# A change to a kernel

A Trainium2 kernel in raw Bass for eight cores. Each change is traced through the code before it is run; then its result is given, and at the end why.

## The inputs

From the reference program:

~~~python
D_MODEL = 1024
BATCH = 8
SEQ = 2048
DEPTH = 2
DEC_BATCH = 128
DEC_SEQ = 8
PAST_LEN = 16384
D_MIX = D_MODEL
D_A = D_MIX // 2
A_HEADS = 8
A_HEAD_DIM = D_A // A_HEADS
CHUNK = 128
D_B = D_MIX // 4
CONV_B = 31
D_C = D_MIX - D_A - D_B
CONV_C = 3
D_IN = 2 * D_A + 2 * D_B + 3 * D_C
D_FF = 4 * D_MODEL
EPS = 1e-6
def setup_inputs(seed: int = 0) -> dict:
    key = jax.random.key(seed)
    ks = jax.random.split(key, 24)
    nrm = lambda k, shp, sc: jax.random.normal(k, shp, jnp.float32) * sc
    return {
        "x_prompt": nrm(ks[0], (BATCH, SEQ, D_MODEL), 1.0),
        "x_sample": nrm(ks[1], (DEC_BATCH, DEC_SEQ, D_MODEL), 1.0),
        "state_conv_b": nrm(ks[2], (DEPTH, DEC_BATCH, CONV_B - 1, D_B), 0.5),
        "state_conv_c": nrm(ks[3], (DEPTH, DEC_BATCH, CONV_C - 1, D_C), 0.5),
        "norm1_g": 1.0 + nrm(ks[4], (DEPTH, D_MODEL), 0.02),
        "w_in": nrm(ks[5], (DEPTH, D_MODEL, D_IN), D_MODEL ** -0.5),
        "a_ln_g": 1.0 + nrm(ks[6], (DEPTH, D_A), 0.02),
        "a_ln_b": nrm(ks[7], (DEPTH, D_A), 0.02),
        "a_ws": nrm(ks[8], (DEPTH, A_HEADS, CHUNK, CHUNK), CHUNK ** -0.5),
        "a_bias": 1.0 + nrm(ks[9], (DEPTH, A_HEADS, CHUNK), 0.02),
        "b_conv_w": nrm(ks[10], (DEPTH, CONV_B, D_B), CONV_B ** -0.5),
        "b_conv_b": nrm(ks[11], (DEPTH, D_B), 0.02),
        "b_ln_g": 1.0 + nrm(ks[12], (DEPTH, D_B), 0.02),
        "b_ln_b": nrm(ks[13], (DEPTH, D_B), 0.02),
        "c_conv_w": nrm(ks[14], (DEPTH, CONV_C, D_C), CONV_C ** -0.5),
        "w_out": nrm(ks[15], (DEPTH, D_MIX, D_MODEL), D_MIX ** -0.5),
        "norm2_g": 1.0 + nrm(ks[16], (DEPTH, D_MODEL), 0.02),
        "w_ff1": nrm(ks[17], (DEPTH, D_MODEL, D_FF), D_MODEL ** -0.5),
        "w_ff2": nrm(ks[18], (DEPTH, D_FF, D_MODEL), D_FF ** -0.5),
        "norm_f_g": 1.0 + nrm(ks[19], (D_MODEL,), 0.02),
    }
~~~

## The kernel

This version passes the check below. Parts that the changes do not touch are left out, as marked.

~~~python
import numpy as np
from contextlib import ExitStack
import concourse.bass as bass
import concourse.mybir as mybir
from concourse.bass_utils import run_bass_kernel_spmd
F32 = mybir.dt.float32
BF16 = mybir.dt.bfloat16
AF = mybir.ActivationFunctionType
ALU = mybir.AluOpType
D = 1024
DA = 512
DB = 256
DC = 256
DIN = 2304
DFF = 4096
L = 2
TP = 2048
TS = 128
T = TP + TS
NQ = 16
EPS = 1e-6
NCORES = 8
NM = 18
PIECES = [(0, 0, 2), (0, 2, 4), (0, 6, 6), (0, 12, 5), (1, 0, 6), (1, 6, 6), (1, 12, 5)]
NK = len(PIECES)
FLY = [p[0] for p in PIECES]
FT0 = [p[1] for p in PIECES]
NTF = [p[2] for p in PIECES]
NBLK = 4
POS = ["A3", "A4", "N2", "A5", "A6", "A7", "A8", "A9", "B", "N1", "A1", "A2", "K", "C1", "C2", "D"]
WEIGHT = [2, 2, 2, 2, 2, 2, 2, 2, 2, 2, 2, 2, 4, 4, 3, 2]
WINDOW = [((1, "A6"), (3, "A8")), ((3, "A9"), (6, "A8")), ((6, "A9"), (9, "A8")), ((9, "A9"), (12, "A8")), ((12, "A9"), (15, "A8")),
          ((15, "A9"), (18, "N2"))]
WCOL = [(1280, 256), (1024, 256), (1792, 256), (2048, 256), (512, 512), (0, 512), (1536, 256)]
def ly(m):
    return m // 9
def isamp(m):
    return m % 9 == 8
def nt(m):
    return 1 if isamp(m) else 2
def TI(m):
    return 17 * (m // 9) + 2 * (m % 9)
def tile0(m):
    return 2 * (m % 9)
def halos(m):
    return m + 1 - m // 9
def qn1(m):
    return 0 if m == 0 else 2 * m - 1
def qn2(m):
    return 2 * m + 2 if m < NM - 1 else 2 * NM - 1
NSEQ = [nt(0)] + [n for m in range(NM) for n in ([nt(m + 1)] if m + 1 < NM else []) + [nt(m)]]
def NC(q):
    return sum(NSEQ[:q])
def groups1(k):
    n = NTF[k]
    return [(0, n)] if n in (2, 4) else [(0, (n + 1) // 2), ((n + 1) // 2, n // 2)]
def n1u(k):
    return 8 * len(groups1(k))
def rl_depth(k):
    return (2, 512) if NTF[k] == 4 else (3, 384)
def b1(k):
    return sum(NBLK * n1u(i) for i in range(k))
def b2(k):
    return sum(2 * NBLK * NTF[i] for i in range(k))
# ... lines 65 to 71 left out
def first_use(k, b, i):
    return i in [min(x for x in range(n1u(k)) if unit1(k, b, x)[0] == uh) for uh in range(2)]
def last_use(k, b, i):
    return i in [max(x for x in range(n1u(k)) if unit1(k, b, x)[0] == uh) for uh in range(2)]
def squares_for(k, b, t):
    j = 0 if t < groups1(k)[0][1] else 1
    return max(x for x in range(n1u(k)) if unit1(k, b, x)[1] == j) + 1
def slotuse(t, k):
    return sum(1 for i in range(k + 1) if t < NTF[i])
def loads(t, k):
    return slotuse(t, k) - (1 if t < 2 else 0)
def stored(m):
    return m // 2 + m % 2
def piece_of(l, t):
    for k in range(NK):
        if FLY[k] == l and FT0[k] <= t < FT0[k] + NTF[k]:
            return k, t - FT0[k]
def group_of(l, t):
    return 9 * l + t // 2
def last_group(k):
    return group_of(FLY[k], FT0[k] + NTF[k] - 1)
def ending(m):
    for k in range(NK):
        if last_group(k) == m:
            return k
    return None
def early_tiles(k, j):
    t0, n = groups1(k)[j]
    cut = tile0(last_group(k)) - FT0[k]
    return t0, min(t0 + n, cut) - t0
def h2_loads(k, j):
    return sum(1 for i in range(k + 1) if len(groups1(i)) > j and early_tiles(i, j)[1] > 0)
def straight(m):
    return ending(m) is not None
def f1_late(m):
    return any(u[0] < ending(m) and u[2] == 1 for u in units_at(m + 1, "N2"))
def kept(m):
    return sum(1 for i in range(m + 1) if ending(i) is None)
def finals(k, t):
    return sum(NTF[i] for i in range(k) if FLY[i] == L - 1) + t
# ... lines 112 to 133 left out
PLACE = place_units()
def units_at(m, pos):
    return PLACE.get(m * len(POS) + POS.index(pos), [])
class Sems:
    pass
def build_nc():
    nc = bass.Bass("TRN2", target_bir_lowering=False)
    def din(name, shape):
        return nc.dram_tensor(name, list(shape), F32, kind="ExternalInput").ap()
    def dout(name, shape):
        return nc.dram_tensor(name, list(shape), F32, kind="ExternalOutput").ap()
# ... lines 145 to 169 left out
    xm = [nc.dram_tensor("xm%d" % i, [T, D], F32).ap() for i in range(L)]
    xf = nc.dram_tensor("xf", [T, D], F32).ap()
    hd = [nc.dram_tensor("hd%d" % i, [17, 128, D], BF16).ap() for i in range(L)]
    wsd = nc.dram_tensor("wsd", [128, 1024], BF16).ap()
    bdd = nc.dram_tensor("bdd", [128, 1024], BF16).ap()
    bbd = nc.dram_tensor("bbd", [128, 512], F32).ap()
    with ExitStack() as es:
        def sb(name, shape, dt):
            return es.enter_context(nc.sbuf_tensor(name, list(shape), dt))
        def sem(name):
            return es.enter_context(nc.semaphore(name))
        Win = sb("Win", [128, 8, DIN], BF16)
        Wout = sb("Wout", [128, 8, D], BF16)
        W = [sb("W%d" % i, [128, 8, 512], BF16) for i in range(4)]
        XF = sb("XF", [128, 6, D], F32)
        h2T = sb("h2T", [128, 6, 8, 128], BF16)
        aT = sb("aT", [128, 8, 768], BF16)
        XM = [sb("XM%d" % i, [128, 2, D], F32) for i in range(2)]
# ... lines 188 to 193 left out
        G = sb("G", [128, 2, 286], F32)
        CX = sb("CX", [128, 2, 258], F32)
# ... lines 196 to 199 left out
        BD = sb("BD", [128, 8, 128], BF16)
        BB = sb("BB", [128, 4, 128], F32)
# ... lines 202 to 204 left out
        GS = sb("GS", [128, 2, NQ, 38], F32)
        CXS = sb("CXS", [128, 2, NQ, 10], F32)
        gfb = sb("gfb", [128, D], F32)
        rlt = sb("rlt", [128, 3 * 384], BF16)
        ident_bf = sb("ident_bf", [128, 128], BF16)
        hst = sb("hst", [128, 256], F32)
        ones_bf = sb("ones_bf", [128, 64], BF16)
# ... lines 212 to 217 left out
        ps = [es.enter_context(nc.psum_tensor("ps%d" % i, [128, 512], F32)) for i in range(8)]
# ... lines 219 to 236 left out
        WSL = [wsT, wsT1]
        BDL = [BD, BD1]
        BBL = [BB, BB1]
        def bcw(l, k, c):
            j = l * 62 + k * 2 + c
            return cA[:, j:j + 1]
        def bcb(l, c):
            j = 124 + l * 2 + c
            return cA[:, j:j + 1]
        def blg(l, c):
            return cB[:, l * 2 + c:l * 2 + c + 1]
        def blb(l, c):
            return cB[:, 4 + l * 2 + c:5 + l * 2 + c]
        def ccw(l, k, c):
            j = 8 + l * 6 + k * 2 + c
            return cB[:, j:j + 1]
        def lng(l, b):
            return cB[:, 20 + l * 4 + b:21 + l * 4 + b]
        def lnb(l, b):
            return cB[:, 28 + l * 4 + b:29 + l * 4 + b]
        NCST = 36
        def bank_sp(m, i):
            return (2 if m == 0 else 5) + i
        def bank_c1(m):
            return 0 if m == 0 else 7
        def bank_c2(m):
            return 1 if m == 0 else 4
        def bank_wo(m, i):
            return i if m == 0 else 4 + i
        def rl(k, u):
            n, w = rl_depth(k)
            return rlt[:, u % n * w:(u % n + 1) * w]
        def xmix(m, tt):
            return XF[:, tt, :] if m == 0 else XM[m % 2][:, tt, :]
        def q3(ap):
            return ap.rearrange("p (q t) -> p q t", q=NQ)
        S = Sems()
        S.cst = sem("cst")
        S.wm = [sem("wm0"), sem("wm1")]
        S.bias = [sem("bias0"), sem("bias1")]
        S.win = [sem("win%d" % i) for i in range(7)]
        S.wout = sem("wout")
        S.w = [sem("w%d" % i) for i in range(4)]
        S.xml = [sem("xml0"), sem("xml1")]
        S.lnl = sem("lnl")
        S.hst = sem("hst")
        S.gfl = sem("gfl")
        S.h2l = [sem("h2l0"), sem("h2l1")]
        S.gb = [sem("gb0"), sem("gb1")]
        S.xfl = [sem("xfl%d" % i) for i in range(6)]
        S.setl = sem("setl")
        S.xms = [sem("xms0"), sem("xms1")]
        S.hds = sem("hds")
        S.xfs = [sem("xfs%d" % i) for i in range(6)]
        S.spill = sem("spill")
        S.sto = sem("sto")
        S.stp = sem("stp")
        S.ovs = sem("ovs")
        S.consts = sem("consts")
        S.selm = sem("selm")
        S.tril = sem("tril")
        S.p_cst = sem("p_cst")
        S.d_cst = sem("d_cst")
        S.p_ws = sem("p_ws")
        S.a_ws = sem("a_ws")
        S.p_sel = sem("p_sel")
        S.a_sel = sem("a_sel")
        S.p_bd = sem("p_bd")
        S.d_bd = sem("d_bd")
        S.p_rs = sem("p_rs")
        S.d_bb = sem("d_bb")
        S.p_hl = sem("p_hl")
        S.a_hl = sem("a_hl")
        S.a_sq = sem("a_sq")
        S.o_ne = sem("o_ne")
        S.o_rs = sem("o_rs")
        S.d_xn = sem("d_xn")
        S.p_nt = sem("p_nt")
        S.a_nv = sem("a_nv")
        S.p_c = sem("p_c")
        S.p_g = sem("p_g")
        S.p_x = sem("p_x")
        S.p_a = sem("p_a")
        S.p_v = sem("p_v")
        S.p_u = sem("p_u")
        S.p_b = sem("p_b")
        S.p_sp = sem("p_sp")
        S.a_tcp = sem("a_tcp")
        S.a_th = sem("a_th")
        S.a_gv = sem("a_gv")
        S.a_u = sem("a_u")
        S.d_cxh = sem("d_cxh")
        S.d_cx = sem("d_cx")
        S.d_gh = sem("d_gh")
        S.d_g = sem("d_g")
        S.d_cc = sem("d_cc")
        S.d_yc = sem("d_yc")
        S.d_vs = sem("d_vs")
        S.o_vr = sem("o_vr")
        S.d_vn = sem("d_vn")
        S.d_vo = sem("d_vo")
        S.d_mix = sem("d_mix")
        S.d_ya = sem("d_ya")
        S.d_tap = sem("d_tap")
        S.p_ct = sem("p_ct")
        S.d_ys = sem("d_ys")
        S.o_yr = sem("o_yr")
        S.d_yt = sem("d_yt")
        S.p_yb = sem("p_yb")
        S.a_yb = sem("a_yb")
        S.p_wo = sem("p_wo")
        S.d_wo = sem("d_wo")
        S.a_sc = sem("a_sc")
        S.p_st = sem("p_st")
        S.a_st = sem("a_st")
        S.p_sp8 = sem("p_sp8")
        S.a_sp8 = sem("a_sp8")
        S.p_f1 = sem("p_f1")
        S.a_rl = sem("a_rl")
        S.a_f = sem("a_f")
        S.p_f2 = sem("p_f2")
        S.d_x = sem("d_x")
        S.a_zs = sem("a_zs")
        S.o_ze = sem("o_ze")
        S.o_zr = sem("o_zr")
        S.d_y = sem("d_y")
        NHL = 5
        NSS = 5
        def hl_of(m):
            i = m % 9 - m // 9
            return i if 0 <= i < NHL else None
        def hl_count(m):
            return sum(1 for i in range(m) if hl_of(i) is not None)
        def h2s_read(eng, m):
            if kept(m) > 0:
                eng.wait_ge(S.hds, 16 * kept(m))
        def sync_engine(sp):
# ... lines 374 to 406 left out
            def store_x(m):
                s, t0, n = m % 2, tile0(m), nt(m)
                sp.wait_ge(S.d_wo, 2 * TI(m + 1))
                sp.dma_start(out=xm[ly(m)][t0 * 128:(t0 + n) * 128, :].rearrange("(t p) d -> p t d", p=128), in_=XM[s][:, 0:n, :]
                             ).then_inc(S.xms[s], 16)
            def store_h(m):
                t0, n = tile0(m), nt(m)
                sp.wait_ge(S.a_nv, NC(qn2(m) + 1))
                sp.dma_start(out=hd[ly(m)][t0:t0 + n].rearrange("t p f -> p t f"),
                             in_=h2s[:, 0:n, :, :].rearrange("p t c n -> p t (c n)")).then_inc(S.hds, 16)
# ... lines 417 to 424 left out
            def load_gb(l, i):
                src = [norm1_g, norm2_g][i]
                sp.dma_start(out=gb[i][:], in_=src[l:l + 1, :].partition_broadcast(128)).then_inc(S.gb[i], 16)
# ... lines 428 to 445 left out
            def units(us):
                for (k, b, kind, i) in us:
                    if kind == 1 and b == NBLK - 1 and i == n1u(k) - 1 and k + 1 < NK:
                        for j in range(len(groups1(k + 1))):
                            load_h2(k + 1, j)
                    if kind == 2 and b == NBLK - 1 and i >= NTF[k]:
                        store_tile(k, i - NTF[k])
                        if i == 2 * NTF[k] - 1 and k + 1 < NK:
                            load_xf(k + 1)
# ... lines 455 to 468 left out
            def store_prompt_states(l):
                sp.wait_ge(S.a_sp8, 2 * l + 1)
                sp.dma_start(out=ncbp_o[l, :, :], in_=xnf[0:30, 0:256]).then_inc(S.stp, 16)
                sp.wait_ge(S.a_sp8, 2 * l + 2)
                sp.dma_start(out=nccp_o[l, :, :], in_=xnf[0:2, 256:512]).then_inc(S.stp, 16)
# ... lines 474 to 499 left out
            def second_norm(m):
                if not straight(m):
                    store_h(m)
            for m in range(NM):
                load_hist(m)
                if m == 8:
                    sp.wait_ge(S.d_xn, NC(qn1(8) + 1))
                    load_gb(1, 0)
                units(units_at(m, "A3"))
# ... lines 509 to 546 left out
        def tensor_engine(pe):
# ... lines 548 to 555 left out
            def a1(m):
                pe.wait_ge(S.win[0], 32 * (ly(m) + 1))
                pe.wait_ge(S.a_nv, NC(qn1(m) + 1))
                if m == 1:
                    pe.wait_ge(S.a_gv, 2)
                if m > 1:
                    pe.wait_ge(S.d_ya, 2 * m - 1)
                proj(m, 5, 0, 0)
                proj(m, 5, 0, 128).then_inc(S.p_g, 1)
            def a2(m):
                pe.wait_ge(S.win[1], 32 * (ly(m) + 1))
                if m == 1:
                    pe.wait_ge(S.a_u, 1)
                if m > 1:
                    pe.wait_ge(S.d_ya, 2 * m)
                proj(m, 6, 1, 0)
                proj(m, 6, 1, 128).then_inc(S.p_a, 1)
            def a3(m):
                pe.wait_ge(S.win[2], 32 * (ly(m) + 1))
                if m == 1:
                    pe.wait_ge(S.a_nv, NC(qn1(1) + 1))
                    pe.wait_ge(S.a_hl, 2)
                if m > 1:
# ... lines 579 to 581 left out
            def a4(m):
                pe.wait_ge(S.win[3], 32 * (ly(m) + 1))
                pe.wait_ge(S.a_th, m + 1)
                proj(m, 5, 3, 0)
                proj(m, 5, 3, 128).then_inc(S.p_x, 1)
# ... lines 587 to 610 left out
            def spatial(m):
                pe.wait_ge(S.d_vn, TI(m + 1))
                if m == 0:
                    pe.wait_ge(S.a_ws, 2)
                if m == 9:
                    pe.wait_ge(S.setl, 48)
                if m == 8:
                    pe.wait_ge(S.d_bd, 2)
                R = BD if isamp(m) else wsT
                for i in range(2):
                    if m == 0:
                        pe.wait_ge(S.d_bd, 4)
                    elif i == 0:
                        pe.wait_ge(S.a_gv, TI(m + 1))
                        pe.wait_ge(S.d_cx, m + 1)
                    else:
                        pe.wait_ge(S.a_u, 2 * m + 1)
                    for blk in (2 * i, 2 * i + 1):
                        for tt in range(nt(m)):
                            o = (blk % 2) * 256 + tt * 128
                            for h2 in range(2):
                                h = 2 * blk + h2
                                ins = pe.matmul(ps[bank_sp(m, i)][h2 * 64:(h2 + 1) * 64, o:o + 128],
                                                lhsT=vn[:, tt, h * 64:(h + 1) * 64], rhs=R[:, h, :], start=True, stop=True)
                    ins.then_inc(S.p_sp, 1)
            def norm_t(q, banks):
                for tt in range(NSEQ[q]):
                    pe.wait_ge(S.d_xn, NC(q) + tt + 1)
                    for c in range(8):
                        ins = pe.transpose(psb[banks[tt]][:, c * 128:(c + 1) * 128], xn[:, tt, c * 128:(c + 1) * 128], ident_bf[:])
                    ins.then_inc(S.p_nt, 1)
            def n1(m):
                if m > 0:
                    pe.wait_ge(S.a_u, 2 * m)
                    pe.wait_ge(S.d_yc, m)
                norm_t(qn1(m), NB1)
            def n2(m):
                pe.wait_ge(S.d_wo, 2 * TI(m + 1))
# ... lines 649 to 651 left out
                if m == 0:
                    pe.wait_ge(S.a_nv, NC(qn1(1) + 1))
                if isamp(m):
                    pe.wait_ge(S.a_st, NSS * (ly(m) + 1))
                norm_t(qn2(m), NB2)
            def hist(m):
                i = hl_of(m)
                if i is None:
                    return
                n = hl_count(m)
                pe.wait_ge(S.hst, 16 * (n + 1))
                pe.wait_ge(S.a_nv, NC(qn1(m + 1) + 1))
                r = 120 if i < 4 else 32
                for c in range(2):
                    ins = pe.transpose(ps[4][:, c * 128:c * 128 + r], hst[0:r, c * 128:(c + 1) * 128], ident[0:r, 0:r])
                ins.then_inc(S.p_hl, 1)
            def prompt_states(m):
                l = ly(m)
                if m + 1 < NM:
                    pe.wait_ge(S.a_nv, NC(qn1(m + 1) + 1))
                pe.wait_ge(S.d_yc, m + 1)
                for c in range(2):
                    ins = pe.transpose(ps[4][0:30, c * 128:(c + 1) * 128], G[:, c, 256:286], ident[:])
                ins.then_inc(S.p_sp8, 1)
                for c in range(2):
                    ins = pe.transpose(ps[4][0:2, 256 + c * 128:384 + c * 128], CX[:, c, 256:258], ident[:])
                ins.then_inc(S.p_sp8, 1)
            def c1(m):
                pe.wait_ge(S.d_tap, 62 * (m + 1))
                if m == 0:
                    pe.wait_ge(S.d_bb, 8)
                elif m + 1 < NM:
                    pe.wait_ge(S.a_nv, NC(qn1(m + 1) + 1))
                else:
                    pe.wait_ge(S.a_u, 2 * NM)
                for tt in range(nt(m)):
                    for c in range(2):
                        ins = pe.transpose(ps[bank_c1(m)][:, tt * 256 + c * 128:tt * 256 + (c + 1) * 128], acc[:, c, tt * 128:(tt + 1) * 128], ident[:])
                    ins.then_inc(S.p_ct, 1)
            def c2(m):
                n = 128 * nt(m)
                pe.wait_ge(S.d_yt, TI(m + 1))
                if m == 0:
                    pe.wait_ge(S.a_sel, 4)
                elif hl_of(m) is not None:
                    pe.wait_ge(S.a_hl, 2 * (hl_count(m) + 1))
                if isamp(m):
                    pe.wait_ge(S.a_sp8, 2 * (ly(m) + 1))
                for c in range(2):
                    for tt in range(nt(m)):
                        ins = pe.transpose(ps[bank_c2(m)][:, c * n + tt * 128:c * n + (tt + 1) * 128], yt[:, tt, c * 128:(c + 1) * 128], ident[:])
                    ins.then_inc(S.p_yb, 1)
            def wo(m):
                pe.wait_ge(S.wout, 64 * (ly(m) + 1))
                pe.wait_ge(S.d_yc, m + 1)
                pe.wait_ge(S.d_ya, 2 * (m + 1))
                pe.wait_ge(S.a_yb, 2 * (m + 1))
                for tt in range(nt(m)):
                    for half in range(2):
                        if tt == 0 and half == 1 and 0 < m < NM - 1:
                            pe.wait_ge(S.a_th, m + 2)
                        if tt == 1 and half == 0 and 0 < m < NM - 1:
                            pe.wait_ge(S.d_g, m + 2)
                        for k in range(8):
                            ins = pe.matmul(ps[bank_wo(m, 2 * tt + half)][:], lhsT=cat[:, k, tt * 128:(tt + 1) * 128],
                                            rhs=Wout[:, k, half * 512:(half + 1) * 512], start=(k == 0), stop=(k == 7))
                        ins.then_inc(S.p_wo, 1)
            def states(m):
                n = NSS * ly(m)
                pe.wait_ge(S.a_sc, 4 * (ly(m) + 1))
                pe.wait_ge(S.d_yt, TI(m + 1))
                if m + 1 < NM:
                    pe.wait_ge(S.d_g, m + 2)
                for s4 in range(4):
                    if s4 >= 2:
                        pe.wait_ge(S.a_st, n + s4 - 1)
                    for c in range(2):
                        ins = pe.transpose(ps[6 + s4 % 2][0:120, c * 128:(c + 1) * 128], [tcp, th][c][:, s4 * 120:(s4 + 1) * 120], ident[:])
                    ins.then_inc(S.p_st, 1)
                pe.wait_ge(S.a_st, n + 3)
                for c in range(2):
                    ins = pe.transpose(ps[6][0:32, c * 128:(c + 1) * 128], [tcp, th][c][:, 480:512], ident[:])
                ins.then_inc(S.p_st, 1)
            def setup(l):
                if l > 0:
                    pe.wait_ge(S.d_bd, 2 * l)
                    pe.wait_ge(S.d_bb, 4 * l)
                    pe.wait_ge(S.a_sel, 2 * l)
                pe.wait_ge(S.tril, l + 1)
                for hg in range(2):
                    for j in range(4):
                        ins = pe.transpose(ps[2 + hg][:, j * 128:(j + 1) * 128], Wm[l][:, hg * 4 + j, :], ident[:])
                    ins.then_inc(S.p_ws, 1)
                pe.wait_ge(S.selm, 1)
                pe.wait_ge(S.d_cst, 3)
                pe.wait_ge(S.consts, 6)
                for hg in range(2):
                    for j in range(4):
                        ins = pe.matmul(ps[hg][0:8, j * 128:(j + 1) * 128], lhsT=Wm[l][0:8, hg * 4 + j, 0:8], rhs=Sel, start=True,
                                        stop=True)
                    ins.then_inc(S.p_sel, 1)
                for hg in range(2):
                    pe.wait_ge(S.a_ws, 2 * l + hg + 1)
                    pe.wait_ge(S.a_sel, 2 * l + hg + 1)
                    for j in range(4):
                        ins = pe.matmul(ps[2 + hg][:, j * 128:(j + 1) * 128], lhsT=Sel, rhs=tmx[hg][:, j * 128:(j + 1) * 128], start=True,
                                        stop=True)
                    ins.then_inc(S.p_bd, 1)
                for blk in range(4):
                    for h2 in range(2):
                        ins = pe.matmul(ps[0][h2 * 64:(h2 + 1) * 64, blk * 128:(blk + 1) * 128], lhsT=ones_bf[:],
                                        rhs=WSL[l][:, 2 * blk + h2, :], start=True, stop=True)
                ins.then_inc(S.p_rs, 1)
            def f1(k, b, i):
                u = b1(k) + b * n1u(k) + i
                uh, j, hc = unit1(k, b, i)
                t0, n_t = groups1(k)[j]
                if first_use(k, b, i):
                    pe.wait_ge(S.w[uh], 32 * (k * NBLK + b + 1))
                if b == 0 and uh == 0 and hc == 0:
                    if h2_loads(k, j) > 0:
                        pe.wait_ge(S.h2l[j], 16 * h2_loads(k, j))
                    if j == len(groups1(k)) - 1:
                        pe.wait_ge(S.a_nv, NC(qn2(last_group(k)) + 1))
                if u >= 2:
                    pe.wait_ge(S.a_rl, u - 1)
                else:
                    pe.wait_ge(S.d_wo, 4)
                n = 128 * n_t
                for c in range(8):
                    ins = pe.matmul(ps[u % 2][:, 0:n], lhsT=W[uh][:, c, hc % 4 * 128:(hc % 4 + 1) * 128], rhs=h2T[:, t0:t0 + n_t, c, :],
                                    start=(c == 0), stop=(c == 7))
                ins.then_inc(S.p_f1, 1)
            def f2(k, b, i):
                u = b2(k) + b * 2 * NTF[k] + i
                half, t = i // NTF[k], i % NTF[k]
                if t == 0:
                    pe.wait_ge(S.w[2 + half], 32 * (k * NBLK + b + 1))
                pe.wait_ge(S.a_f, b1(k) + b * n1u(k) + squares_for(k, b, t))
                if u >= 2:
                    pe.wait_ge(S.d_x, u - 1)
                else:
                    pe.wait_ge(S.d_wo, 4)
                for c in range(8):
                    ins = pe.matmul(ps[2 + u % 2][:], lhsT=aT[:, c, t * 128:(t + 1) * 128], rhs=W[2 + half][:, c, :], start=(c == 0),
                                    stop=(c == 7))
                ins.then_inc(S.p_f2, 1)
            def units(us):
                for (k, b, kind, i) in us:
                    if kind == 1:
                        f1(k, b, i)
                    else:
                        f2(k, b, i)
            NB1, NB2 = [7, 4], [6, 7]
            pe.wait_ge(S.consts, 4)
            pe.wait_ge(S.cst, 16 * 7)
            pe.transpose(ps[0][:, 0:128], cstA, ident[:]).then_inc(S.p_cst, 1)
            pe.transpose(ps[1][:, 0:NCST], cstB[0:NCST, :], ident[0:NCST, 0:NCST]).then_inc(S.p_cst, 1)
            n1(0)
            a1(0)
            a2(0)
            for m in range(NM):
                if m == 0:
                    setup(0)
                a3(m)
                units(units_at(m, "A3"))
                a4(m)
                if m == 0:
                    setup(1)
                units(units_at(m, "A4"))
                if m > 0:
                    n2(m - 1)
                units(units_at(m, "N2"))
                av(m, 0)
                units(units_at(m, "A5"))
                if nt(m) == 2:
                    av(m, 1)
                units(units_at(m, "A6"))
                au(m, 0)
                units(units_at(m, "A7"))
                au(m, 1)
                units(units_at(m, "A8"))
                a9(m)
                units(units_at(m, "A9"))
                spatial(m)
                units(units_at(m, "B"))
                if m + 1 < NM:
                    n1(m + 1)
                units(units_at(m, "N1"))
                if m + 1 < NM:
                    a1(m + 1)
                units(units_at(m, "A1"))
                if m + 1 < NM:
                    a2(m + 1)
                units(units_at(m, "A2"))
                hist(m)
                if isamp(m):
                    prompt_states(m)
                units(units_at(m, "K"))
                c1(m)
                units(units_at(m, "C1"))
                c2(m)
                units(units_at(m, "C2"))
                wo(m)
                units(units_at(m, "D"))
                if isamp(m):
                    states(m)
            units(units_at(NM, "A3"))
            units(units_at(NM, "A4"))
            n2(NM - 1)
            units(units_at(NM, "N2"))
            units(stage_units(NK - 1))
        def scalar_engine(act):
            def norm_sq(m, q):
                if q > 0:
                    act.wait_ge(S.p_nt, NC(q))
                for tt in range(nt(m)):
                    if q == qn2(m):
                        act.wait_ge(S.d_wo, 2 * TI(m) + 2 * tt + 2)
                    ins = act.activation(out=xn[:, tt, :], in_=xmix(m, tt) if q == qn2(m) else XM[m % 2][:, tt, :], func=AF.Square, scale=1.0 / 32.0,
                                         accum_out=nst[:, q % 2, 0, tt:tt + 1])
                ins.then_inc(S.a_sq, 1)
            def n1s(m):
                act.wait_ge(S.xml[m % 2], 16 * (m // 2 + 1))
                norm_sq(m, qn1(m))
            def n1v(m):
                if m > 0:
                    act.wait_ge(S.p_b, m)
                for tt in range(nt(m)):
                    act.wait_ge(S.p_nt, NC(qn1(m)) + tt + 1)
                    act.activation(out=hT[:, :, tt * 128:(tt + 1) * 128], in_=psb[[7, 4][tt]].rearrange("p (c n) -> p c n", c=8),
                                   func=AF.Copy).then_inc(S.a_nv, 1)
            def n2s(m):
                if isamp(m):
                    act.wait_ge(S.stp, 32 * (ly(m) + 1))
                norm_sq(m, qn2(m))
            def n2v(m):
                k = ending(m)
                if k is None:
                    act.wait_ge(S.p_sp, 2 * (m + 1))
                    act.wait_ge(S.d_ya, 2 * (m + 1))
                elif k > 0:
                    act.wait_ge(S.p_f1, b1(k))
                for tt in range(nt(m)):
                    act.wait_ge(S.p_nt, NC(qn2(m)) + tt + 1)
                    dst = h2s[:, tt, :, :] if k is None else h2T[:, tile0(m) - FT0[k] + tt, :, :]
                    act.activation(out=dst, in_=psb[6 + tt].rearrange("p (c n) -> p c n", c=8), func=AF.Copy
                                   ).then_inc(S.a_nv, 1)
            def a2(m):
                n = 256 * nt(m)
                act.wait_ge(S.p_g, m + 1)
                if m > 0:
                    act.wait_ge(S.d_yc, m)
                act.activation(out=th[:, :n], in_=ps[5][:, :n], func=AF.Tanh, scale=0.5).then_inc(S.a_th, 1)
            def a3(m):
                n = 256 * nt(m)
                act.wait_ge(S.p_c, m + 1)
                if m > 0:
                    act.wait_ge(S.p_yb, 2 * m)
                    act.wait_ge(S.d_cx, m)
                if m == 9:
                    act.wait_ge(S.p_st, NSS)
                act.activation(out=tcp[:, :n], in_=ps[4][:, :n], func=AF.Copy).then_inc(S.a_tcp, 1)
            def av(m, tt):
                act.wait_ge(S.p_v, TI(m) + tt + 1)
                if m > 0:
                    act.wait_ge(S.d_vn, TI(m))
                if m == 9:
                    act.wait_ge(S.ovs, 16)
                act.activation(out=gv[:, tt, :], in_=ps[4 + tt][:], func=AF.Gelu_apprx_tanh).then_inc(S.a_gv, 1)
            def au(m, j):
                n = 128 * nt(m)
                act.wait_ge(S.p_u, 2 * m + j + 1)
                if m > 0:
                    h2s_read(act, m - 1)
                act.activation(out=uT[:, 2 * j:2 * j + 2, :n], in_=ps[6 + j][:, 0:2 * n].rearrange("p (c t) -> p c t", c=2),
                               func=AF.Gelu_apprx_tanh).then_inc(S.a_u, 1)
            def hist(m):
                i = hl_of(m)
                if i is None:
                    return
                act.wait_ge(S.p_hl, hl_count(m) + 1)
                for c in range(2):
                    if i < 4:
                        act.activation(out=GS[:, c, i * 4:(i + 1) * 4, 0:30],
                                       in_=ps[4][:, c * 128:c * 128 + 120].rearrange("p (q t) -> p q t", q=4), func=AF.Copy,
                                       scale=2.0).then_inc(S.a_hl, 1)
                    else:
                        act.activation(out=CXS[:, c, :, 0:2], in_=q3(ps[4][:, c * 128:c * 128 + 32]), func=AF.Copy).then_inc(S.a_hl, 1)
            def c2(m):
                n = 128 * nt(m)
                if m > 0:
                    act.wait_ge(S.p_wo, 2 * TI(m))
                if m == 9:
                    act.wait_ge(S.sto, 16 * NSS)
                act.activation(out=tab[:], in_=mhalf[:, 0:1], func=AF.Silu)
                act.wait_ge(S.p_yb, 2 * m + 2)
                for c in range(2):
                    act.activation(out=cat[:, 4 + c, :n], in_=ps[bank_c2(m)][:, c * n:(c + 1) * n], func=AF.Silu, scale=blg(ly(m), c),
                                   bias=blb(ly(m), c)).then_inc(S.a_yb, 1)
            def prompt_states(m):
                l = ly(m)
                act.wait_ge(S.p_nt, NC(qn1(min(m + 1, NM - 1)) + 1))
                act.wait_ge(S.p_sp8, 2 * l + 2)
                act.activation(out=xnf[0:30, 0:256], in_=ps[4][0:30, 0:256], func=AF.Copy, scale=0.5).then_inc(S.a_sp8, 1)
                act.activation(out=xnf[0:2, 256:512], in_=ps[4][0:2, 256:512], func=AF.Copy).then_inc(S.a_sp8, 1)
            def states(m):
                act.wait_ge(S.p_yb, 2 * (m + 1))
                act.wait_ge(S.d_g, min(m + 2, NM))
                act.wait_ge(S.d_cx, m + 1)
                act.wait_ge(S.p_wo, 2 * TI(m + 1))
                for c in range(2):
                    act.activation(out=q3([tcp, th][c][:, 0:480]), in_=GS[:, c, :, 8:38], func=AF.Copy).then_inc(S.a_sc, 1)
                    act.activation(out=q3([tcp, th][c][:, 480:512]), in_=CXS[:, c, :, 8:10], func=AF.Copy).then_inc(S.a_sc, 1)
            def states_out(m):
                n = NSS * ly(m)
                for s4 in range(4):
                    act.wait_ge(S.p_st, n + s4 + 1)
                    act.activation(out=so[0:120, s4, :], in_=ps[6 + s4 % 2][0:120, 0:256], func=AF.Copy, scale=0.5
                                   ).then_inc(S.a_st, 1)
                act.wait_ge(S.p_st, n + 5)
                act.activation(out=hst[0:32, :], in_=ps[6][0:32, 0:256], func=AF.Copy).then_inc(S.a_st, 1)
            def setup(l):
                for hg in range(2):
                    act.wait_ge(S.p_ws, 2 * l + hg + 1)
                    act.activation(out=WSL[l][:, hg * 4:(hg + 1) * 4, :], in_=ps[2 + hg][:].rearrange("p (c t) -> p c t", c=4),
                                   func=AF.Copy).then_inc(S.a_ws, 1)
                for hg in range(2):
                    act.wait_ge(S.p_sel, 2 * l + hg + 1)
                    if l > 0:
                        act.wait_ge(S.p_bd, 2 * l)
                    act.activation(out=tmx[hg], in_=ps[hg][0:8, :], func=AF.Copy).then_inc(S.a_sel, 1)
            def f1(k, b, i):
                u = b1(k) + b * n1u(k) + i
                n = 128 * groups1(k)[unit1(k, b, i)[1]][1]
                act.wait_ge(S.p_f1, u + 1)
                if u >= 3:
                    act.wait_ge(S.a_f, max(u - rl_depth(k)[0] + 1, b1(k)))
                if b == 0 and i < 3 and finals(k, 0) > 0:
                    act.wait_ge(S.a_zs, finals(k, 0))
                act.activation(out=rl(k, u)[:, :n], in_=ps[u % 2][:, :n], func=AF.Relu).then_inc(S.a_rl, 1)
                if i > 0:
                    square(k, b, i - 1)
                if i == n1u(k) - 1:
                    square(k, b, i)
            def square(k, b, i):
                u = b1(k) + b * n1u(k) + i
                uh, j, hc = unit1(k, b, i)
                t0, n_t = groups1(k)[j]
                if uh == 0 and hc == 0 and k + b > 0:
                    pk, pb = (k, b - 1) if b > 0 else (k - 1, NBLK - 1)
                    act.wait_ge(S.p_f2, b2(pk) + (pb * 2 + 1) * NTF[pk] + min(t0 + n_t, NTF[pk]))
                act.wait_ge(S.a_rl, u + 1)
# ... lines 1005 to 1015 left out
            def units(us):
                for (k, b, kind, i) in us:
                    if kind == 1:
                        f1(k, b, i)
                    elif FLY[k] == L - 1 and b == NBLK - 1 and i >= NTF[k]:
                        final_sq(k, i - NTF[k])
# ... lines 1022 to 1076 left out
        def vector_engine(dve):
# ... lines 1078 to 1102 left out
            def some_taps(m, n):
                for _ in range(min(n, 62 * (m + 1) - taps[0])):
                    tap(m)
# ... lines 1106 to 1255 left out
            def wo(m):
                if m == 0:
                    dve.wait_ge(S.p_sel, 4)
                for tt in range(nt(m)):
                    for half in range(2):
                        u = 2 * TI(m) + 2 * tt + half
                        dve.wait_ge(S.p_wo, u + 1)
                        h = slice(half * 512, (half + 1) * 512)
                        dve.tensor_tensor(out=xmix(m, tt)[:, h], in0=ps[bank_wo(m, 2 * tt + half)][:], in1=XM[m % 2][:, tt, h], op=ALU.add
                                          ).then_inc(S.d_wo, 1)
# ... lines 1266 to 1275 left out
            def f2(k, b, i):
                u = b2(k) + b * 2 * NTF[k] + i
                half, t = i // NTF[k], i % NTF[k]
                dve.wait_ge(S.p_f2, u + 1)
                if b == 0 and half == 0:
                    if k == 0:
                        dve.wait_ge(S.d_wo, 2 * TI(1))
                    else:
                        dve.wait_ge(S.xfl[t], 16 * loads(t, k))
                if b > 0:
                    dve.wait_ge(S.d_x, u - 2 * NTF[k] + 1)
                x = XF[:, t, half * 512:(half + 1) * 512]
                dve.tensor_tensor(out=x, in0=ps[2 + u % 2][:], in1=x, op=ALU.add).then_inc(S.d_x, 1)
# ... lines 1289 to 1294 left out
            def units(us, m, fill=4):
                for (k, b, kind, i) in us:
                    if kind == 2:
                        f2(k, b, i)
                        if FLY[k] == L - 1 and b == NBLK - 1:
                            if i > NTF[k]:
                                final(k, i - NTF[k] - 1)
                            if i == 2 * NTF[k] - 1:
                                final(k, NTF[k] - 1)
                    if m is not None:
                        some_taps(m, 3 if kind == 1 else 1)
                if m is not None and not us:
                    some_taps(m, fill)
            TAPS = dict(C1=4, C2=8, D=12, A3=16, A4=20, N2=24, A5=28, A6=33, A7=38, A8=43, A9=46, N1=48, A1=53, A2=58)
            def even(m, pos):
                if m is not None and m < 3:
                    some_taps(m, max(0, TAPS[pos] + 62 * m - taps[0]))
            def first_group():
# ... lines 1313 to 1326 left out
                some_taps(0, 4)
                norm_x(1, qn1(1), 0)
                some_taps(0, 62)
                ya(0, 0)
                ystat(0)
                ya(0, 1)
                ynorm(0)
                glu(1)
                some_taps(1, 12)
                wo(0)
                some_taps(1, 6)
            norm_x(0, qn1(0), 0)
            dve.wait_ge(S.p_cst, 1)
            dve.tensor_scalar(out=cA[:, 0:124], in0=ps[0][:, 0:124], scalar1=0.5, scalar2=None, op0=ALU.mult).then_inc(S.d_cst, 1)
            dve.tensor_copy(out=cA[:, 124:128], in_=ps[0][:, 124:128]).then_inc(S.d_cst, 1)
            dve.wait_ge(S.p_cst, 2)
            dve.tensor_copy(out=cB[:, 0:NCST], in_=ps[1][:, 0:NCST]).then_inc(S.d_cst, 1)
            dve.wait_ge(S.d_cst, 3)
            glu(0)
            for m in range(NM):
                if m == 0:
                    first_group()
                    continue
                units(units_at(m, "A3"), m, 3)
                even(m, "A3")
                norm_x(m - 1, qn2(m - 1), 1)
                cx(m)
                units(units_at(m, "A4"), m, 9)
                even(m, "A4")
                convc(m, 0)
                units(units_at(m, "N2"), m, 9)
                even(m, "N2")
                vstat(m, 0)
                units(units_at(m, "A5"), m)
                even(m, "A5")
                if nt(m) == 2:
                    vstat(m, 1)
                units(units_at(m, "A6"), m)
                even(m, "A6")
                convc(m, 1)
                units(units_at(m, "A7"), m)
                even(m, "A7")
                vnorm(m)
                convc(m, 2)
                units(units_at(m, "A8"), m)
                even(m, "A8")
                yc(m)
                units(units_at(m, "A9"), m)
                even(m, "A9")
                if m + 1 < NM:
                    norm_x(m + 1, qn1(m + 1), 0)
                units(units_at(m, "B"), None if m + 1 < NM else m)
                ya(m, 0)
                units(units_at(m, "N1"), m, 0)
                even(m, "N1")
                ya(m, 1)
                units(units_at(m, "A1"), m)
                even(m, "A1")
                if isamp(m):
                    vout(m)
                units(units_at(m, "A2"), m)
                even(m, "A2")
                units(units_at(m, "K"), m)
                some_taps(m, 62)
                nx = m + 1 if m + 1 < NM else None
                if m + 1 < NM:
                    glu(m + 1)
                ystat(m)
                at_c1 = units_at(m, "C1")
                if m + 1 < NM:
                    some_taps(m + 1, 1)
                    units(at_c1[:1], None)
                    at_c1 = at_c1[1:]
                    some_taps(m + 1, 1)
                ynorm(m)
                units(at_c1, nx)
                even(nx, "C1")
                units(units_at(m, "C2"), nx, 9)
                even(nx, "C2")
                wo(m)
                units(units_at(m, "D"), nx, 9)
                even(nx, "D")
            units(units_at(NM, "A3"), None)
            norm_x(NM - 1, qn2(NM - 1), 1)
            units(units_at(NM, "A4"), None)
            units(units_at(NM, "N2"), None)
            units(stage_units(NK - 1), None)
        def gpsimd_engine(pool):
            def load_win(l, blocks):
                for j in blocks:
                    c0, n = WCOL[j]
                    for kh in range(2):
                        pool.dma_start(out=Win[:, kh * 4:(kh + 1) * 4, c0:c0 + n],
                                       in_=w_in[l, kh * 512:(kh + 1) * 512, c0:c0 + n].rearrange("(k p) n -> p k n", p=128)
                                       ).then_inc(S.win[j], 16)
            def load_wout(l):
                for kh in range(4):
                    pool.dma_start(out=Wout[:, kh * 2:(kh + 1) * 2, :],
                                   in_=w_out[l, kh * 256:(kh + 1) * 256, :].rearrange("(k p) n -> p k n", p=128)).then_inc(S.wout, 16)
            def load_w(B, j):
                if B >= NK * NBLK:
                    return
                k, b = B // NBLK, B % NBLK
                l = FLY[k]
                for kh in range(2):
                    r = kh * 512
                    if j < 2:
                        src = w_ff1[l, r:r + 512, b * 1024 + j * 512:b * 1024 + (j + 1) * 512]
                    else:
                        src = w_ff2[l, b * 1024 + r:b * 1024 + r + 512, (j - 2) * 512:(j - 1) * 512]
                    pool.dma_start(out=W[j][:, kh * 4:(kh + 1) * 4, :], in_=src.rearrange("(k p) n -> p k n", p=128)).then_inc(S.w[j], 16)
            def norm(q, n):
                pool.wait_ge(S.a_sq, q + 1)
                s = nst[:, q % 2]
                pool.tensor_scalar(out=s[:, 1, 0:n], in0=s[:, 0, 0:n], scalar1=EPS, scalar2=None, op0=ALU.add).then_inc(S.o_ne, 1)
                pool.wait_ge(S.o_ne, q + 1)
                pool.tensor_tensor(out=s[:, 2, 0:n], in0=s[:, 1, 0:n], in1=mhalf[:, 0:n], op=ALU.pow).then_inc(S.o_rs, 1)
            def vpow(m):
                n = nt(m)
                pool.wait_ge(S.d_vs, 3 * TI(m + 1))
                pool.tensor_tensor(out=vst[:, 0:n, 9], in0=vst[:, 0:n, 8], in1=mhalf[:, 0:n], op=ALU.pow).then_inc(S.o_vr, 1)
            def ypow(m):
                n = nt(m)
                pool.wait_ge(S.d_ys, 2 * TI(m + 1) + m + 1)
                pool.tensor_tensor(out=yst[:, 0:n, 9], in0=yst[:, 0:n, 8], in1=mhalf[:, 0:n], op=ALU.pow).then_inc(S.o_yr, 1)
            def final(k, t):
                z = finals(k, t)
                s = fst[:, z % 2]
                pool.wait_ge(S.a_zs, z + 1)
                if z >= 2:
                    pool.wait_ge(S.d_y, z - 1)
                pool.tensor_scalar(out=s[:, 1:2], in0=s[:, 0:1], scalar1=EPS, scalar2=None, op0=ALU.add).then_inc(S.o_ze, 1)
                pool.wait_ge(S.o_ze, z + 1)
                pool.tensor_tensor(out=s[:, 2:3], in0=s[:, 1:2], in1=mhalf[:, 0:1], op=ALU.pow).then_inc(S.o_zr, 1)
            def units(us):
                for (k, b, kind, i) in us:
                    B = k * NBLK + b
                    if kind == 1 and last_use(k, b, i):
                        pool.wait_ge(S.p_f1, b1(k) + b * n1u(k) + i + 1)
                        load_w(B + 1, unit1(k, b, i)[0])
                    if kind == 2 and i % NTF[k] == NTF[k] - 1:
                        pool.wait_ge(S.p_f2, b2(k) + b * 2 * NTF[k] + i + 1)
                        load_w(B + 1, 2 + i // NTF[k])
                    if kind == 2 and FLY[k] == L - 1 and b == NBLK - 1 and i >= NTF[k]:
                        final(k, i - NTF[k])
            def tril(l):
                pool.wait_ge(S.wm[l], 16)
                pool.affine_select(out=Wm[l][:, :, :], in_=Wm[l][:, :, :], pattern=[[0, 8], [-1, 128]], compare_op=ALU.is_ge, fill=0.0,
                                   base=0, channel_multiplier=1).then_inc(S.tril, 1)
            load_win(0, (0, 1))
            pool.memset(ident[:], 0.0).then_inc(S.consts, 1)
            pool.memset(mhalf[:], -0.5).then_inc(S.consts, 1)
            pool.wait_ge(S.consts, 2)
            pool.affine_select(out=ident[:], in_=ident[:], pattern=[[-1, 128]], compare_op=ALU.not_equal, fill=1.0, base=0,
                               channel_multiplier=1).then_inc(S.consts, 1)
            norm(qn1(0), 2)
            pool.wait_ge(S.consts, 3)
            pool.tensor_copy(out=ident_bf[:], in_=ident[:]).then_inc(S.consts, 1)
            load_win(0, (2, 3, 4, 5, 6))
            pool.memset(ones_bf[:], 1.0).then_inc(S.consts, 1)
            pool.memset(Msk, 1.0).then_inc(S.consts, 1)
            pool.wait_ge(S.consts, 6)
            for t in range(NQ):
                pool.tensor_copy(out=Sel[:, t * 8:(t + 1) * 8], in_=ident[0:8, 0:8])
            pool.affine_select(out=q3(Msk), in_=q3(Msk), pattern=[[-8, NQ], [0, 8]], compare_op=ALU.is_ge, fill=0.0, base=0,
                               channel_multiplier=1).then_inc(S.consts, 1)
            pool.wait_ge(S.consts, 7)
            pool.affine_select(out=q3(Msk), in_=q3(Msk), pattern=[[8, NQ], [0, 8]], compare_op=ALU.is_ge, fill=0.0, base=7,
                               channel_multiplier=-1).then_inc(S.selm, 1)
            tril(0)
            load_wout(0)
            tril(1)
            def next_win(m, sem_done, j):
                if m == 8:
                    pool.wait_ge(sem_done[0], sem_done[1])
                    load_win(1, (j,))
            for m in range(NM):
                units(units_at(m, "A3"))
                next_win(m, (S.p_c, 9), 2)
                units(units_at(m, "A4"))
                next_win(m, (S.p_x, 9), 3)
                units(units_at(m, "N2"))
                units(units_at(m, "A5"))
                next_win(m, (S.p_v, 17), 4)
                units(units_at(m, "A6"))
                vpow(m)
                units(units_at(m, "A7"))
                units(units_at(m, "A8"))
                next_win(m, (S.p_u, 18), 5)
                if m + 1 < NM:
                    norm(qn1(m + 1), nt(m + 1))
                if m == 0:
                    for j in range(4):
                        load_w(0, j)
                units(units_at(m, "A9"))
                next_win(m, (S.p_b, 9), 6)
                for pos in ("B", "N1", "A1", "A2"):
                    units(units_at(m, pos))
                if m == 7:
                    pool.wait_ge(S.p_a, 9)
                    load_win(1, (0, 1))
                units(units_at(m, "K"))
                ypow(m)
                units(units_at(m, "C1"))
                units(units_at(m, "C2"))
                if m == 8:
                    pool.wait_ge(S.p_wo, 2 * TI(m + 1))
                    load_wout(1)
                units(units_at(m, "D"))
                norm(qn2(m), nt(m))
            units(units_at(NM, "A3"))
            units(units_at(NM, "A4"))
            units(units_at(NM, "N2"))
            units(stage_units(NK - 1))
        with nc.Block() as block:
            block.tensor(tensor_engine)
            block.scalar(scalar_engine)
            block.vector(vector_engine)
            block.gpsimd(gpsimd_engine)
            block.sync(sync_engine)
    return nc
_NC_CACHE = {}
def kernel(x_prompt, x_sample, state_conv_b, state_conv_c, norm1_g, w_in, a_ln_g, a_ln_b, a_ws, a_bias,
           b_conv_w, b_conv_b, b_ln_g, b_ln_b, c_conv_w, w_out, norm2_g, w_ff1, w_ff2, norm_f_g):
    f32 = lambda a: np.ascontiguousarray(np.asarray(a, dtype=np.float32))
    x_prompt, x_sample = f32(x_prompt), f32(x_sample)
    state_conv_b, state_conv_c = f32(state_conv_b), f32(state_conv_c)
    shared = dict(norm1_g=f32(norm1_g), w_in=f32(w_in), a_ln_g=f32(a_ln_g), a_ln_b=f32(a_ln_b), a_ws=f32(a_ws),
                  a_bias=f32(a_bias), b_conv_w=f32(b_conv_w), b_conv_b=f32(b_conv_b), b_ln_g=f32(b_ln_g),
                  b_ln_b=f32(b_ln_b), c_conv_w=f32(c_conv_w), w_out=f32(w_out), norm2_g=f32(norm2_g),
                  w_ff1=f32(w_ff1), w_ff2=f32(w_ff2), norm_f_g=f32(norm_f_g))
    in_maps = []
    for c in range(NCORES):
        xs = x_sample[c * NQ:(c + 1) * NQ].reshape(TS, D)
        m = dict(shared)
        m["xin"] = np.ascontiguousarray(np.concatenate([x_prompt[c], xs], axis=0))
        m["scb"] = np.ascontiguousarray(state_conv_b[:, c * NQ:(c + 1) * NQ].reshape(L, NQ * 30, DB))
        m["scc"] = np.ascontiguousarray(state_conv_c[:, c * NQ:(c + 1) * NQ].reshape(L, NQ * 2, DC))
        in_maps.append(m)
    if "nc" not in _NC_CACHE:
        _NC_CACHE["nc"] = build_nc()
    nc = _NC_CACHE["nc"]
    res = run_bass_kernel_spmd(nc, in_maps, core_ids=list(range(NCORES)))
    R = res.results
    y_prompt = np.stack([R[c]["y"][:TP] for c in range(NCORES)], axis=0)
    y_sample = np.concatenate([R[c]["y"][TP:].reshape(NQ, 8, D) for c in range(NCORES)], axis=0)
    ncb_p = np.stack([R[c]["ncb_p"] for c in range(NCORES)], axis=1)
    ncc_p = np.stack([R[c]["ncc_p"] for c in range(NCORES)], axis=1)
    ncb_s = np.concatenate([R[c]["ncb_s"].reshape(L, NQ, 30, DB) for c in range(NCORES)], axis=1)
    ncc_s = np.concatenate([R[c]["ncc_s"].reshape(L, NQ, 2, DC) for c in range(NCORES)], axis=1)
    v_s = np.concatenate([R[c]["v_s"].reshape(L, NQ, 8, DA) for c in range(NCORES)], axis=1)
    return (y_prompt.astype(np.float32), y_sample.astype(np.float32), ncb_p.astype(np.float32), ncc_p.astype(np.float32),
            ncb_s.astype(np.float32), ncc_s.astype(np.float32), v_s.astype(np.float32))
~~~

## The check

Each version is built for the chip and then run in the instruction-level simulator with its race detector on. The run must end, and the outputs must be finite and agree with the reference within bounds. A version can fail by a data race, a semaphore race, a deadlock, NaN or inf, wrong values, a read of memory that it has not written, or a refusal by the build. The simulator fills memory that was never written with NaN and refuses most reads of bytes that still belong to an earlier tile.

## Change 1, to the kernel above

~~~diff
--- before.py
+++ after.py
@@ -802,13 +802,19 @@
                         f1(k, b, i)
                     else:
                         f2(k, b, i)
+            def busy(b, n):
+                for _ in range(n):
+                    pe.matmul(ps[b][:, 0:128], lhsT=ident_bf[:], rhs=ident_bf[:], start=True, stop=True)
             NB1, NB2 = [7, 4], [6, 7]
             pe.wait_ge(S.consts, 4)
+            busy(2, 56)
             pe.wait_ge(S.cst, 16 * 7)
             pe.transpose(ps[0][:, 0:128], cstA, ident[:]).then_inc(S.p_cst, 1)
             pe.transpose(ps[1][:, 0:NCST], cstB[0:NCST, :], ident[0:NCST, 0:NCST]).then_inc(S.p_cst, 1)
             n1(0)
+            busy(2, 12)
             a1(0)
+            busy(2, 20)
             a2(0)
             for m in range(NM):
                 if m == 0:
@@ -835,8 +841,12 @@
                 units(units_at(m, "A9"))
                 spatial(m)
                 units(units_at(m, "B"))
+                if m == 0:
+                    busy(0, 28)
                 if m + 1 < NM:
                     n1(m + 1)
+                if m == 0:
+                    busy(0, 12)
                 units(units_at(m, "N1"))
                 if m + 1 < NM:
                     a1(m + 1)
@@ -850,7 +860,11 @@
                 units(units_at(m, "K"))
                 c1(m)
                 units(units_at(m, "C1"))
+                if m == 0:
+                    busy(2, 40)
                 c2(m)
+                if m == 0:
+                    busy(2, 12)
                 units(units_at(m, "C2"))
                 wo(m)
                 units(units_at(m, "D"))
@@ -1479,9 +1493,9 @@
             pool.wait_ge(S.consts, 2)
             pool.affine_select(out=ident[:], in_=ident[:], pattern=[[-1, 128]], compare_op=ALU.not_equal, fill=1.0, base=0,
                                channel_multiplier=1).then_inc(S.consts, 1)
-            norm(qn1(0), 2)
             pool.wait_ge(S.consts, 3)
             pool.tensor_copy(out=ident_bf[:], in_=ident[:]).then_inc(S.consts, 1)
+            norm(qn1(0), 2)
             load_win(0, (2, 3, 4, 5, 6))
             pool.memset(ones_bf[:], 1.0).then_inc(S.consts, 1)
             pool.memset(Msk, 1.0).then_inc(S.consts, 1)
~~~

### Trace

1. The hunks, in order.
 - (a) New PE helper `busy(b, n)`: n matmuls of `ident_bf` by `ident_bf` into `ps[b][:, 0:128]`, with no wait and no increment.
 - (b) `busy(2, 56)` after `pe.wait_ge(S.consts, 4)`, then `busy(2, 12)` after `n1(0)` and `busy(2, 20)` after `a1(0)`. Bank 2.
 - (c) At m = 0, `busy(0, 28)` after `spatial` and `busy(0, 12)` after `n1(1)`. Bank 0.
 - (d) At m = 0, `busy(2, 40)` between `c1` and `c2`, and `busy(2, 12)` after `c2`. Bank 2.
 - (e) GpSimd: `norm(qn1(0), 2)` moves from before `pool.wait_ge(S.consts, 3)` to after the `ident_bf` copy. Semaphores `a_sq`, `o_ne`, `o_rs`, `consts`.

2. Helper operands. `ident_bf` is [128, 128] BF16 in SBUF, and the output is 128 fp32 columns, 512 bytes, inside one 2 KiB bank. TensorE writes PSUM, so the form is legal. `start=True` on every call means nothing accumulates. Is `ident_bf` written before the first read? GpSimd increments `consts` for the ident memset (1), the mhalf memset (2), the affine select (3) and the copy into `ident_bf` (4). The waits at 2 and at 3 order the earlier ones. The PE waits for 4 before `busy(2, 56)`. Closed by `pe.wait_ge(S.consts, 4)`.

3. Can 4 be reached without the copy? The next `consts` increment, the `ones_bf` memset, is issued later on GpSimd. Now `norm`, with its wait `pool.wait_ge(S.o_ne, q + 1)`, lies between the two, so the memset is no nearer to the copy than it was. The PE's wait for 4 stood there already and is unaltered.

4. The moved `norm(qn1(0), 2)`. It waits `a_sq >= 1`, adds EPS, waits `o_ne >= 1`, then does the pow with `mhalf`. `mhalf` is written before `pool.wait_ge(S.consts, 2)`, which still precedes it. Could the move make a cycle? `a_sq` comes from ScalarE `norm_sq(0, 0)`, which waits on `xml[0]`; with q = 0 there is no `p_nt` wait. The ident copy no longer sits behind that chain, so the PE is released earlier. `norm_t(0)` waits on `d_xn`, which follows `o_rs`, and GpSimd reaches `o_rs` without anything from the PE. No cycle.

5. Early bank 2. The first other use of bank 2 is `setup(0)`: `pe.transpose(ps[2 + hg][:, j * 128:...])`. The earlier PE work uses bank 0 and bank 1 (constants), banks 7 and 4 (`NB1`), and 5 and 6 (`a1`, `a2`, as their ScalarE/VectorE partners and the `proj` arguments indicate; `proj` itself is left out). No other engine has a bank 2 result to read before `p_ws` reaches 1. The 56, 12 and 20 matmuls are therefore followed on the same engine by the transposes. The Trainium skill's tensor-engine page states that matmuls start and complete in program order, so the WAW closes on that.

6. Bank 0 after `spatial(0)`. `setup(1)` last writes `ps[0]` with the row sums and increments `p_rs`; VectorE reads them and raises `d_bb` to 8. `c1(0)`, the next original writer of bank 0, has `pe.wait_ge(S.d_bb, 8)`. `busy(0, 28)` comes before that wait. What does the PE hold by then? `setup(1)` waited `d_bb >= 4`; `spatial(0)` waited `d_vn >= 2`, `a_ws >= 2` and `d_bd >= 4`. Whether VectorE's last `d_bb` reads precede `vnorm(0)` depends on `first_group`'s missing opening and on the VectorE `setup`, both left out. If they come first, `d_vn` covers them on the FIFO queue; otherwise this is a race. It stays open as possible only.

7. `busy(0, 12)` after `n1(1)`: by then the PE has also waited `d_yc >= 1` and the `d_xn` of norm 1. That narrows the same question but the deciding lines are the same unseen ones.

8. Bank 2 between `c1(0)` and `c2(0)`. What does bank 2 hold? `bank_sp(0, 0)` = 2, so `spatial(0)` writes the first half of the spatial result there: for blk = 0, tt = 0, o = 0, so columns 0:128 carry heads 0 and 1, exactly the columns that `busy` writes. `ya` is left out, but the bank guards identify its reader: `a1(m)` writes bank 5 after `d_ya >= 2m - 1`, and bank 5 is `bank_sp(m-1, 0)`; `a2(m)` writes bank 6 after `d_ya >= 2m`. So `ya(m, 0)` is the reader of `bank_sp(m, 0)`, and for m = 0 that is bank 2. In the original code the next PE write to bank 2 is `wo(0)` with `bank_wo(0, 2)` = 2, after `pe.wait_ge(S.d_ya, 2 * (m + 1))` = 2.

9. Does any PE wait between `spatial(0)` and `busy(2, 40)` imply that `ya(0, 0)` has read? Listing them:
 - `n1(1)`: `a_u >= 2`, `d_yc >= 1`, `d_xn` for queue index 1.
 - `a1(1)`: `win[0]`, `a_nv` for norm 1, `a_gv >= 2` (the `d_ya` wait needs m > 1).
 - `a2(1)`: `win[1]`, `a_u >= 1`.
 - `hist(0)`: `hst >= 16`, `a_nv` again.
 - `c1(0)`: `d_tap >= 62`, `d_bb >= 8`.
 No unit runs at m = 0, if placement follows `WINDOW`, which starts at (1, "A6"); `place_units` is left out.

10. Where these stand in VectorE order. The printed tail of `first_group` includes, in this order, `norm_x(1, qn1(1), 0)`, `some_taps(0, 62)`, `ya(0, 0)`, `ystat(0)`, `ya(0, 1)`, `ynorm(0)`. `d_tap` reaches 62 with the last tap, and `ya(0, 0)` comes after it. So the strongest VectorE wait held by the PE ends one step before the reader. Could ScalarE carry `d_ya` through `a_nv`? Its printed `d_ya` wait is in `n2v`, only when `ending(m)` is None; `last_group(0)` = group_of(0, 1) = 0, so `ending(0)` = 0 and that wait is skipped for m = 0. `n1v(1)` waits only `p_b` and `p_nt`. No ordering is found.

11. Timing of that gap: when the last tap completes, `c1(0)` is released for four transposes and then 40 matmuls into bank 2, while VectorE starts `ya(0, 0)` on bank 2 after the same tap. The write and the read are unordered, and near in time. The PSUM page of the Trainium skill says a TensorE write beside a VectorE read in one bank and quadrant is a collision; if the write came first, the identity product would replace spatial results.

12. `busy(2, 12)` after `c2(0)`: `c2` waits `d_yt >= 2`, from `ynorm(0)`, which VectorE issues after `ya(0, 0)` and `ya(0, 1)`. `wo(0)` then rewrites bank 2 on the same engine with `start=(k == 0)`. This one closes.

13. Weighing. Hunks (a), (b) and (e) hold, and the last call of (d) holds. Bank 0 in (c) is open on unseen lines. `busy(2, 40)` writes `ps[2][:, 0:128]` without `d_ya`, while `ya(0, 0)` still has those columns to read, on every schedule with nothing between them. Corrupted finite values could follow, but the detector should meet the unordered PSUM access first. The forecast is a data race on bank 2.

Verdict before the run: it fails with a data race (chance of passing: 5 in 100).

### Result

The version failed with a data race.

~~~text
PsumBankConflict: PSUM bank conflict (core 0): PE WRITE(ps2) and the earlier DVE WRITE(ps2) both use PSUM bank 2, partitions 0-31, and nothing orders them: the earlier instruction is DVE instruction #102 and engine PE is only synchronized with DVE instructions through #100.
Prior Instruction I-14297 : DVE TensorScalarPtr out=[dt.float32@ps2_set+256:[[512, 128], [1, 256]]] in=[dt.float32@ps2_set+256:[[512, 128], [1, 256]], dt.float32@cB_set+21:[[36, 128], [1, 1]], dt.float32@BB_set+128:[[512, 128], [0, 2], [1, 128]]] op0=AluOpType.mult reverse0=False op1=AluOpType.add reverse1=False apply_transpose=False is_tensor_scalar_addr=False is_scalar_tensor_tensor=True is_tensor_tensor_scan=False negate_second_output=False  update:S[d_mix]++1
Current Instruction I-508 :  PE Matmult out=[dt.float32@ps2_set:[[512, 128], [1, 128]]] in=[dt.bfloat16@ident_bf_set:[[128, 128], [1, 128]], dt.bfloat16@ident_bf_set:[[128, 128], [1, 128]]] start_tensor_calc=True stop_tensor_calc=True tile_size=(128, 128) tile_position=(0, 0) 
~~~

## Trying a fix

Steps 8 to 11 found this fault. PE I-508 is a `busy(2, 40)` matmul; DVE #102, which raises `d_mix`, is `ya(0, 0)` on block 1 in bank 2. The PE is ordered only through #100. Bank 1 is free there: `setup(1)` already waited `a_sel` up to 4.

~~~diff
--- before.py
+++ after.py
@@ -862,5 +862,5 @@
                 units(units_at(m, "C1"))
                 if m == 0:
-                    busy(2, 40)
+                    busy(1, 40)
                 c2(m)
                 if m == 0:
~~~

Before `c2(0)` bank 1 holds only spent results: the constants, covered by `d_cst` 3, and the selection products, covered by `a_sel` 4. `c2(0)` overwrites it next on the PE. `busy(2, 12)` follows `d_yt` 2, hence `ya(0, 0)`. No wait is added, so no cycle. Bank 0 after `spatial(0)` rests on left-out lines, but its likely conflict would come earlier than the one reported. A left-out reader of bank 1 is the remaining risk. Chance of passing: 88 in 100.

The patched version passed the check.

The pass confirms that 40 matmuls in bank 1 before `c2(0)` raise no race; it was not run on a chip. The patch cures the fault, adds no wait and keeps every filler call. Naming #102 `ya(0, 0)` rests on a left-out body, as does bank 1 having no other reader. The bank 0 calls after `spatial(0)` and the moved `norm` ran only with the rest and are not proven alone.

## Why change 1 failed

The message's rule is per PSUM bank: a TensorE write and a VectorE access to one bank and partitions need an order between them even where their columns are disjoint. Before the change, the next PE write to that bank after `spatial(0)` was in `wo(0)`, behind `pe.wait_ge(S.d_ya, 2 * (m + 1))`.

A chip could be harmed: the Trainium skill's PSUM page says that such accesses to one bank and quadrant at once raise `PSUM_COLLISION`.

The trace in hindsight. Steps 9 and 10 decided it, and they hold. Step 8 called `ya` only the reader; the message shows an in-place write as well.

Step 13 overreaches with "still has those columns to read, on every schedule": nothing fixes the order, and in the failing run the VectorE access came first.

Steps 6 and 7 left bank 0 open on unseen lines; the report names only bank 2, and the patched version passes with those calls still in bank 0. Steps 8, 10 and 12 lean on left-out bodies of `ya` and `ynorm`; step 9 on `place_units`.

To carry over. When filler matmuls are put into a PSUM bank, find every access by another engine to that bank in the 32-partition quadrants that the fillers write, and check that a chain of waits orders each one before or after them; disjoint columns do not help.
